# A change to a kernel

A Trainium2 kernel in raw Bass. Each change is traced through the code before it is run; then its result is given, and at the end why.

## The inputs

From the reference program:

~~~python
D_MODEL = 1024
BATCH = 1
SEQ = 2048
DEPTH = 1
DEC_BATCH = 8
DEC_SEQ = 8
PAST_LEN = 8192
PAGE_SIZE = 128
MIX_WIDTH = D_MODEL
ATT_WIDTH = MIX_WIDTH // 2
HEAD_DIM = 64
N_HEADS = ATT_WIDTH // HEAD_DIM
POOL_WIDTH = MIX_WIDTH - ATT_WIDTH
POOL_WINDOWS = (2, 4, 8, 16)
N_POOL_GROUPS = len(POOL_WINDOWS)
POOL_GROUP_DIM = POOL_WIDTH // N_POOL_GROUPS
MAX_WINDOW = max(POOL_WINDOWS)
IN_WIDTH = 3 * ATT_WIDTH + N_HEADS + POOL_WIDTH
D_FF = ((8 * D_MODEL // 3 + 127) // 128) * 128
CONV_WIDTH = 3
Q_BLOCK = 128
LN_EPS = 1e-5
ATTN_SCALE = HEAD_DIM ** -0.5
ALPHA = (2 * DEPTH) ** 0.25
BETA = (8 * DEPTH) ** -0.25
FORGET_BIAS_MIN = 3.0
FORGET_BIAS_MAX = 10.0
FORGET_W_SCALE = 0.1
NEG_INF = -1e30
kernel_name = "hymba_fox_pool_convffn_step"
~~~

The reference program's inputs, by name, type and shape:

~~~text
x_prompt: float32 [1, 2048, 1024]
x_sample: float32 [8, 8, 1024]
cache_k: float32 [1, 640, 128, 8, 64]
cache_v: float32 [1, 640, 128, 8, 64]
cache_logf: float32 [1, 640, 128, 8]
state_pool: float32 [1, 8, 15, 512]
state_conv: float32 [1, 8, 2, 5632]
page_table: int32 [8, 64]
w_in: float32 [1, 1024, 2056]
b_f: float32 [1, 8]
w_pool: float32 [1, 4, 128, 128]
pool_scale: float32 [1, 512]
w_out: float32 [1, 1024, 1024]
ln1_g: float32 [1, 1024]
ln1_b: float32 [1, 1024]
w_up: float32 [1, 1024, 5632]
b_up: float32 [1, 5632]
w_conv: float32 [1, 3, 5632]
b_conv: float32 [1, 5632]
w_down: float32 [1, 2816, 1024]
ln2_g: float32 [1, 1024]
ln2_b: float32 [1, 1024]
~~~

## The kernel

This version passes the check below. Parts that the changes do not touch are left out, as marked.

~~~python
from contextlib import ExitStack
import numpy as np
import concourse.bass as bass
from concourse import mybir
F32 = mybir.dt.float32
BF16 = mybir.dt.bfloat16
F32R = mybir.dt.float32r
I32 = mybir.dt.int32
ALU = mybir.AluOpType
ACT = mybir.ActivationFunctionType
AXX = mybir.AxisListType.X
P = 128
D = 1024
DC = D // P
SEQ = 2048
NB, NT = 8, 8
S = NB * NT
# ... lines 18 to 25 left out
FF = 2816
FC = FF // P
# ... lines 28 to 30 left out
TILES = SEQ // P
# ... lines 32 to 35 left out
TB = 512
BLOCKS = SEQ // TB
ds = bass.ds
# ... lines 39 to 53 left out
class Link:
    def __init__(self, eng, sem):
        self.eng, self.sem, self.base, self.n = eng, sem, 0, 0
    def __call__(self, ins):
        self.n += 1
        ins.then_inc(self.sem, 1)
        self.eng.wait_ge(self.sem, self.base + self.n)
    def enter(self, base):
        self.base, self.n = base, 0
def stage_project(nc, io, sc, persist):
# ... lines 64 to 67 left out
    with ExitStack() as ctx:
# ... lines 69 to 88 left out
        stored = [m.sem("stored0"), m.sem("stored1")]
# ... lines 90 to 95 left out
        def _(sp):
# ... lines 97 to 102 left out
            def load(t, buf):
                sp.wait_ge(x_read, t - 1)
                sp.dma_start(xin[:, buf, :], io["x_prompt"][0, ds(t * P, P), :]).then_inc(x_in[buf], 16)
# ... lines 106 to 125 left out
            for par in range(2):
                sp.wait_ge(stored[par], 48 * (TILES // 2))
        @block.tensor
        def _(pe):
# ... lines 130 to 159 left out
            pe.wait_ge(w_in, 16 * (1 + DC))
# ... lines 161 to 182 left out
        def _(act):
            def x_out(t, par):
                act.wait_ge(x_read, t + 1)
                nc.scalar.copy(xT[:, par, 0:4, :], ps_x[:, 0, :].rearrange("p (c t) -> p c t", c=4)).then_inc(xT_act, 1)
            def groups(i, par, dst):
                for g in range(NG):
                    n = NG * par + g
                    if n % 2 == 0:
                        act.wait_ge(proj[0], NG * i + n // 2 + 1)
                        nc.scalar.copy(dst[:, GO[g]:GO[g] + GC[g]], ps_p[:, 0, 0:GC[g]]).then_inc(prow_act, 1)
            def store(t, i, par):
                row = prow[:, par, :]
                act.wait_ge(prow_act, NG * i + (3 if par == 0 else 5))
                act.wait_ge(prow_dve, NG * i + (2 if par == 0 else 5))
                act.dma_start(io["k_prompt"][ds(t * P, P), :], row[:, AW:2 * AW]).then_inc(stored[par], 16)
                act.dma_start(io["v_prompt"][ds(t * P, P), :], row[:, 2 * AW:3 * AW]).then_inc(stored[par], 16)
                act.wait_ge(trq, t + 1)
                act.wait_ge(trk, t + 1)
                act.dma_start(sc["qkT"][:, :, ds(t * P, P)].rearrange("a p t -> p a t"),
                              qkT[:, par, :, :]).then_inc(stored[par], 16)
            x_out(0, 0)
            with act.Fori(0, TILES // 2) as i:
                for par in range(2):
                    t = 2 * i + par
                    act.wait_ge(stored[par], 48 * i)
# ... lines 208 to 218 left out
        def _(dve):
# ... lines 220 to 224 left out
            def groups(i, par, dst):
                for g in range(NG):
                    n = NG * par + g
                    if n % 2 == 1:
                        dve.wait_ge(proj[1], NG * i + n // 2 + 1)
                        nc.vector.tensor_copy(dst[:, GO[g]:GO[g] + GC[g]], ps_p[:, 1, 0:GC[g]]).then_inc(prow_dve, 1)
            x_out(0, 0)
            with dve.Fori(0, TILES // 2) as i:
                for par in range(2):
                    t = 2 * i + par
                    dve.wait_ge(stored[par], 48 * i)
# ... lines 236 to 271 left out
def stage_gates_pool(nc, io, sc, persist):
    with ExitStack() as ctx:
# ... lines 274 to 280 left out
        before = m.sb("before", [P, P])
# ... lines 282 to 304 left out
        stored = m.sem("stored")
# ... lines 306 to 310 left out
        def _(sp):
# ... lines 312 to 320 left out
            sp.dma_start(sc["aug"][:, 1, :], onerow[:, :]).then_inc(stored, 16)
            sp.dma_start(sc["aug"][:, 2, :], onerow[:, :]).then_inc(stored, 16)
            sp.wait_ge(lf_ready, 1)
            lfv = lf[:, :].rearrange("p (t h) -> p t h", h=H)
            sp.dma_start(io["logf_prompt"].rearrange("(t p) h -> p t h", p=P), lfv[:, 0:TILES, :]).then_inc(stored, 16)
            sp.dma_start(io["logf_sample"], lfv[0:S, TILES, :]).then_inc(stored, 16)
            sp.wait_ge(cs_ready, 2)
            sp.dma_start(sc["aug"][:, 0, :].rearrange("h (t p) -> t h p", p=P), cs[:, 0, :]).then_inc(stored, 16)
            sp.dma_start(sc["aug"][:, 3, :].rearrange("h (t p) -> t h p", p=P), cs[:, 1, :]).then_inc(stored, 16)
            sp.dma_start(sc["negc_s"], css[:, :]).then_inc(stored, 16)
# ... lines 331 to 335 left out
            sp.wait_ge(stored, 16 * 7)
# ... lines 337 to 339 left out
        def _(dve):
            link = Link(dve, chain)
# ... lines 342 to 351 left out
            nc.vector.scalar_tensor_tensor(lf[:, :], f, 0.0, lp[:, :], ALU.min, ALU.subtract).then_inc(lf_ready, 1)
# ... lines 353 to 359 left out
            for g in range(G):
# ... lines 361 to 365 left out
                for k in range(g + 1):
                    sh = 1 << k
                    dst, dsts = (wa, sa) if k % 2 == 0 else (wb, sb_)
# ... lines 369 to 376 left out
                nc.vector.scalar_tensor_tensor(
                    pooled[:, g % 2, SEQ:].rearrange("p (b t) -> p b t", b=NB), srcs[:, :, MAXW - 1:],
                    0.5 ** (g + 1), uTs[:, g, :, MAXW - 1:], ALU.mult, ALU.subtract).then_inc(pooled_ready, 1)
# ... lines 380 to 409 left out
def stage_attention(nc, io, sc, persist):
# ... lines 411 to 416 left out
    def blocks(n, j):
        return min(4, order[n][1] + 1 - 4 * j)
    with ExitStack() as ctx:
# ... lines 420 to 424 left out
        row = m.sb("row", [P, 2, SEQ])
# ... lines 426 to 438 left out
        stored = [m.sem("stored0"), m.sem("stored1")]
# ... lines 440 to 508 left out
        def _(dve):
            link = Link(dve, chain)
            NL = 2 * NR
            def copy_logits(i, n):
# ... lines 513 to 521 left out
                link(nc.vector.reduce_max(top[:, k:k + 1], mx[:, k, 0:parts[n]], AXX))
                nc.vector.tensor_scalar(nbias[:, k:k + 1], top[:, k:k + 1], -SCALE, None, ALU.mult)\
                    .then_inc(max_ready, 1)
            with dve.Fori(0, H // 2) as i:
                link.enter(NL * i)
                copy_logits(i, 0)
                for n in range(NR):
# ... lines 529 to 531 left out
                    for j in range(parts[n]):
                        c, w = first[n] + j, blocks(n, j) * P
# ... lines 534 to 538 left out
                    link(nc.vector.reciprocal(rec[:, k:k + 1], total[:, k:k + 1]))
                    if n in (0, TILES):
                        dve.wait_ge(stored[par], 16 * i)
# ... lines 542 to 545 left out
        def _(act):
            def store(i, par):
                act.wait_ge(o_out, NR * i + TILES * (par + 1))
                act.dma_start(sc["att"].rearrange("(t p) (h d) -> p h t d", p=P, d=HD)[:, ds(2 * i + par, 1), :, :],
                              oh[:, par, :, :].unsqueeze(1)).then_inc(stored[par], 16)
            with act.Fori(0, H // 2) as i:
                for n in range(NR):
                    k, w = n % 2, (order[n][1] + 1) * P
                    act.wait_ge(max_ready, NR * i + n + 1)
                    nc.scalar.activation(row[:, k, 0:w], row[:, k, 0:w], ACT.Exp, bias=nbias[:, k:k + 1],
                                         scale=SCALE, accum_out=total[:, k:k + 1]).then_inc(exp_done, 1)
                    if n == TILES + 2:
                        store(i, 0)
                store(i, 1)
            for par in range(2):
                act.wait_ge(stored[par], 16 * H // 2)
class Norm:
    def __init__(self, nc, m, gain, shift):
# ... lines 564 to 568 left out
        self.scaled, self.normed, self.gained = m.sem("scaled"), m.sem("normed"), m.sem("gained")
    STEPS = 7
    def vector(self, dve, link, r, n, k, rows):
        nc, mv = self.nc, self.mv
        for h in range(2):
            nc.vector.bn_stats(self.stats[0:rows, h, :], r[:, h * 512:(h + 1) * 512]) if h == 0 else \
                link(nc.vector.bn_stats(self.stats[0:rows, h, :], r[:, h * 512:(h + 1) * 512]))
        nc.vector.memset(self.spare[0:rows, :], 0.0)
        link(nc.vector.bn_aggr(mv[0:rows, k, :], self.stats[0:rows, :, :].rearrange("p a b -> p (a b)")))
        var, root, inv, t1 = (x[0:rows, k:k + 1] for x in (self.var, self.root, self.inv, self.t1))
        nc.vector.tensor_scalar(var, mv[0:rows, k, 1:2], EPS, None, ALU.add).then_inc(self.var_ready, 1)
        dve.wait_ge(self.root_ready, n + 1)
        link(nc.vector.reciprocal(inv, root))
        link(nc.vector.tensor_tensor(t1, inv, inv, ALU.mult))
        link(nc.vector.tensor_tensor(t1, t1, var, ALU.mult))
        link(nc.vector.tensor_scalar(t1, t1, -0.5, 1.5, ALU.mult, ALU.add))
        link(nc.vector.tensor_tensor(inv, inv, t1, ALU.mult))
        nc.vector.tensor_scalar(r, r, mv[0:rows, k, 0:1], inv, ALU.subtract, ALU.mult).then_inc(self.normed, 1)
    def scalar(self, act, n, k, rows):
        act.wait_ge(self.var_ready, n + 1)
        self.nc.scalar.activation(self.root[0:rows, k:k + 1], self.var[0:rows, k:k + 1], ACT.Sqrt)\
            .then_inc(self.root_ready, 1)
    def pool(self, pool, r, n, rows):
        pool.wait_ge(self.normed, n + 1)
        self.nc.gpsimd.tensor_tensor(r, r, self.gain[0:rows, :], ALU.mult).then_inc(self.scaled, 1)
        pool.wait_ge(self.scaled, n + 1)
        self.nc.gpsimd.tensor_tensor(r, r, self.shift[0:rows, :], ALU.add).then_inc(self.gained, 1)
def stage_mix(nc, io, sc, persist, sample):
    tag, rows, tiles, xsrc = ("Ds", S, 1, "x_sample") if sample else ("Dp", P, TILES, "x_prompt")
    with ExitStack() as ctx:
        m = Mem(nc, ctx, tag)
        ident = persist["ident"]
        w = m.sb("w", [P, DC, D])
        gain, shift = m.sb("gain", [P, D]), m.sb("shift", [P, D])
        norm = Norm(nc, m, gain, shift)
        att = m.sb("att", [P, 2, AW])
        xin = m.sb("xin", [P, 2, D])
        eT = m.sb("eT", [P, 2, DC, P])
        r = m.sb("r", [P, 2, D])
        rT = m.sb("rT", [P, 2, DC, P])
# ... lines 609 to 616 left out
        y_done, y_read, x_read = m.sem("y_done"), m.sem("y_read"), m.sem("x_read")
        rT_done, rT_copied = m.sem("rT_done"), m.sem("rT_copied")
        stored = [m.sem("stored0"), m.sem("stored1")]
        chain = m.sem("chain")
        def schedule(fori, step, last):
            step(0, 0, 0, False)
            if tiles > 1:
                with fori(0, tiles // 2 - 1) as i:
                    step(2 * i + 1, i, 1, True)
                    step(2 * i + 2, i + 1, 0, True)
                step(tiles - 1, tiles // 2 - 1, 1, True)
            last(tiles - 1, (tiles - 1) // 2, (tiles - 1) % 2)
        block = ctx.enter_context(nc.Block())
        @block.sync
        def _(sp):
            for c in range(DC):
# ... lines 633 to 635 left out
            def load_x(t, par):
                src = io[xsrc].rearrange("b t d -> (b t) d")
                sp.dma_start(xin[0:rows, par, :], src if sample else src[ds(t * P, P), :]).then_inc(x_in[par], 16)
            def load_att(t, par):
                if not sample:
                    sp.dma_start(att[:, par, :], sc["att"][ds(t * P, P), :]).then_inc(a_in[par], 16)
            def load_pool(t, par):
                tile = TILES if sample else t
                sp.dma_start(eT[:, par, AC:DC, 0:rows], sc["poolT"][ds(tile, 1), :, :, 0:rows]
                             .rearrange("n p g t -> (n p) g t")).then_inc(p_in[par], 16)
            for t in range(min(2, tiles)):
                load_att(t, t)
                load_x(t, t)
                load_pool(t, t)
            if tiles > 1:
                with sp.Fori(1, tiles // 2) as i:
                    for par in range(2):
# ... lines 653 to 657 left out
                        sp.wait_ge(y_read, t - 1)
                        load_x(t, par)
        @block.tensor
        def _(pe):
            pe.wait_ge(w_in, 16 * DC)
            def normed_transposes(t, par):
                pe.wait_ge(norm.gained, t + 1)
                pe.wait_ge(rT_copied, t)
                for c in range(DC):
                    last = nc.tensor.transpose(ps_r[:, c // 4, (c % 4) * P:(c % 4) * P + rows],
                                               r[0:rows, par, c * P:(c + 1) * P], ident[0:rows, 0:rows])
# ... lines 669 to 675 left out
            def step(t, i, par, previous):
                pe.wait_ge(p_in[par], 16 * i + 16)
                pe.wait_ge(a_copied, t + 1)
                if not isinstance(t, int) or t >= 2:
                    pe.wait_ge(y_read, t - 1)
                for h in range(2):
                    for c in range(DC):
                        last = nc.tensor.matmul(ps_y[0:rows, par, h, :], eT[:, par, c, 0:rows],
                                                w[:, c, h * 512:(h + 1) * 512], start=c == 0, stop=c == DC - 1)
                last.then_inc(y_done, 1)
                if not isinstance(t, int) or t < tiles - 1:
# ... lines 687 to 689 left out
            if not sample:
                att_transposes(0, 0, 0)
            schedule(pe.Fori, step, lambda t, i, par: normed_transposes(t, par))
        @block.vector
        def _(dve):
            link = Link(dve, chain)
            def step(t, i, par, previous):
                link.enter(norm.STEPS * t)
                dve.wait_ge(x_in[par], 16 * i + 16)
                dve.wait_ge(y_done, t + 1)
                dve.wait_ge(stored[par], 32 * i)
                row = r[0:rows, par, :]
                for h in range(2):
                    last = nc.vector.scalar_tensor_tensor(row[:, h * 512:(h + 1) * 512], xin[0:rows, par, h * 512:(h + 1) * 512],
                                                          ALPHA, ps_y[0:rows, par, h, :], ALU.mult, ALU.add)
                last.then_inc(y_read, 1)
                dve.wait_ge(y_read, t + 1)
                norm.vector(dve, link, row, t, par, rows)
            schedule(dve.Fori, step, lambda t, i, par: None)
        @block.gpsimd
        def _(pool):
            pool.wait_ge(g_in, 32)
            schedule(pool.Fori, lambda t, i, par, previous: norm.pool(pool, r[0:rows, par, :], t, rows),
                     lambda t, i, par: None)
        @block.scalar
        def _(act):
            def finish(t, i, par):
                act.wait_ge(rT_done, t + 1)
                act.wait_ge(stored[par], 32 * i)
                for h in range(2):
                    last = nc.scalar.copy(rT[:, par, 4 * h:4 * h + 4, 0:rows],
                                          ps_r[:, h, :].rearrange("p (c t) -> p c t", c=4)[:, :, 0:rows])
                last.then_inc(rT_copied, 1)
                act.wait_ge(rT_copied, t + 1)
                row, tile = (SEQ, TILES) if sample else (t * P, t)
                act.dma_start(sc["x1"][ds(row, rows), :], r[0:rows, par, :]).then_inc(stored[par], 16)
                act.dma_start(sc["x1T"][ds(tile, 1), :, :, 0:rows].rearrange("n p c t -> (n p) c t"),
                              rT[:, par, :, 0:rows]).then_inc(stored[par], 16)
            def att_out(t, par):
                act.wait_ge(a_done, t + 1)
                nc.scalar.copy(eT[:, par, 0:AC, :], ps_a[:, :].rearrange("p (c t) -> p c t", c=AC)).then_inc(a_copied, 1)
            def step(t, i, par, previous):
                if not isinstance(t, int) or t < tiles - 1:
                    att_out(t + 1, 1 - par)
                norm.scalar(act, t, par, rows)
                if previous:
                    finish(t - 1, i if par else i - 1, 1 - par)
            if sample:
                nc.scalar.copy(eT[:, 0, 0:AC, 0:rows], persist["attT_s"][:, :, :]).then_inc(a_copied, 1)
            else:
                att_out(0, 0)
            schedule(act.Fori, step, finish)
            for par in range(min(2, tiles)):
                act.wait_ge(stored[par], 32 * ((tiles + 1) // 2))
def stage_prepare(nc, io, sc, persist):
    with ExitStack() as ctx:
# ... lines 746 to 776 left out
        stored, q_stored = m.sem("stored"), m.sem("q_stored")
# ... lines 778 to 780 left out
        def _(sp):
            for dst, name in ((sel[:, :, :], "c_seln"), (nmask[:, :], "c_nmask"), (rowmask[:, :], "c_rowmask"),
                              (later[:, :], "c_later"), (latep[:, :], "c_latep"), (ids[:, :], "page_rows")):
                sp.dma_start(dst, io[name]).then_inc(cin, 16)
# ... lines 785 to 794 left out
            with sp.Fori(0, NB // 2) as i:
                sp.wait_ge(wT_ready, i + 1)
                sp.dma_start(sc["wT"][ds(i, 1), :, :].rearrange("a p c -> (a p) c"), wT[:, :]).then_inc(stored, 16)
            sp.wait_ge(stored, 16 * NB // 2)
# ... lines 799 to 809 left out
        def _(dve):
            link = Link(dve, chain)
# ... lines 812 to 822 left out
            for b in range(4):
                for g in range(2):
                    part = slice(b * 32, (b + 1) * 32)
                    last = nc.vector.tensor_copy(
                        qbd[part, 4 * g:4 * g + 4, :, b, :].rearrange("p s f q -> p f s q"),
                        qT[part, g, :, :].rearrange("p f (s q) -> p f s q", s=4))
# ... lines 829 to 834 left out
            for i in range(NB // 2):
# ... lines 836 to 838 left out
                link(nc.vector.reduce_sum(tot[:, :], lin[:, i % 2, :].rearrange("p (t h) -> p h t", h=H), AXX))
# ... lines 840 to 847 left out
                if i:
                    dve.wait_ge(stored, 16 * i)
# ... lines 850 to 857 left out
        def _(pe):
# ... lines 859 to 861 left out
            for g in range(2):
                for st in range(2):
# ... lines 864 to 866 left out
                    for half in range(2):
                        for hs in range(4):
                            f = 2 * (4 * st + hs) + half
                            last = nc.tensor.matmul(out[32 * hs:32 * hs + 32, :], qT[0:32, g, f, :], kT[:, g, f, :],
                                                    start=False, stop=half == 1, skip_group_check=True)
# ... lines 872 to 890 left out
class Decode:
# ... lines 892 to 895 left out
        self.nc, self.io, self.sc, self.persist = nc, io, sc, persist
# ... lines 897 to 912 left out
        sem = m.sem
# ... lines 914 to 923 left out
    def consts(self, sp):
        for dst, name in ((self.sel[:, :, :], "c_sel"), (self.lsel[:, :, :], "c_lsel"), (self.osel[:, :, :], "c_osel"),
                          (self.ids[:, :], "page_ids")):
            sp.dma_start(dst, self.io[name]).then_inc(self.cin, 16)
    def load_seq(self, sp, s, i2, sp_):
# ... lines 929 to 931 left out
        sp.dma_start(self.qbd[:, sp_, :, :], self.sc["qbd"][ds(s, 1), :, :].rearrange("a p (f c) -> (a p) f c", f=16))\
            .then_inc(self.seq_in[sp_], 16)
        sp.dma_start(self.vnew[:, sp_, :], self.sc["vgrp"][ds(s, 1), :, :].rearrange("a t c -> (a t) c"))\
            .then_inc(self.seq_in[sp_], 16)
        sp.dma_start(self.wT[:, sp_, :], self.sc["wT"][ds(i2, 1), :, sp_ * 2048:(sp_ + 1) * 2048]
                     .rearrange("a p c -> (a p) c")).then_inc(self.seq_in[sp_], 16)
    def load_k(self, sp, s, u, buf):
        n = self.UN * s + u
        _, pages = self.nc.values_load_multi_w_load_instructions(
            self.ids[0:1, ds(4 * n, 4)], engines=(mybir.EngineType.SP,), min_val=0, max_val=NPOOL - 1)
        sp.wait_ge(self.k_turned, n + 1)
        for j in range(4):
            sp.dma_start(self.kin[:, buf, j, :], self.io["cache_k"][ds(pages[j], 1), :, :].rearrange("a t c -> (a t) c"))\
                .then_inc(self.k_in[buf], 16)
    def load_v(self, sp, s, u, buf):
        n = self.UN * s + u
        _, pages = self.nc.values_load_multi_w_load_instructions(
            self.ids[0:1, ds(4 * n, 4)], engines=(mybir.EngineType.SP,), min_val=0, max_val=NPOOL - 1)
        sp.wait_ge(self.pv_done, self.PARTS * s + u)
        for j in range(4):
            sp.dma_start(self.vin[32 * j:32 * j + 32, buf, :, :],
                         self.io["cache_v"][ds(pages[j], 1), :, :].rearrange("a (b t) c -> (a t) b c", b=4))\
# ... lines 954 to 974 left out
    def maximum(self, dve, s, sp_):
        nc, lg = self.nc, self.logits
        dve.wait_ge(self.exp_done, self.PARTS * s)
        nc.vector.tensor_copy(lg[:, sp_, :, NPG * 32:], self.persist["snew"][:, ds(s, 1), :, :]
# ... lines 979 to 998 left out
    def finish_dve(self, dve, s, sp_):
# ... lines 1000 to 1008 left out
        for hh in range(2):
            part = slice(64 * hh, 64 * hh + 64)
            last = nc.vector.tensor_copy(self.persist["attT_s"][part, :, ds(NT * s, NT)],
                                         self.ps_t[part, 2 * P + 16:2 * P + 80].rearrange("p (c e) -> p c e", c=AC)
                                         [:, :, NT * hh:NT * hh + NT])
        last.then_inc(self.out_dve, 1)
    def exp(self, act, s, u, par, sp_):
# ... lines 1016 to 1018 left out
        for st in range(2):
            last = self.nc.scalar.activation(self.ecur[:, par, st, :], self.logits[:, sp_, st, ds(u * P, P)], ACT.Exp,
                                             bias=self.nbias[:, sp_, st:st + 1], scale=SCALE,
                                             accum_out=self.sums[:, sp_, st, ds(u + 1, 1)])
# ... lines 1023 to 1033 left out
    def copy_s(self, act, s, u, par, sp_):
# ... lines 1035 to 1037 left out
        self.nc.scalar.copy(self.logits[:, sp_, :, ds(u * P, P)],
# ... lines 1039 to 1041 left out
    def qk(self, pe, s, u, par, sp_):
# ... lines 1043 to 1045 left out
        for st in range(2):
            out = self.ps_s[:, par, st * P:(st + 1) * P]
            nc.tensor.matmul(out, self.sel[:, st, :], self.wT[:, sp_, ds(u * P, P)], start=True, stop=False,
                             skip_group_check=True)
            for half in range(2):
                for hs in range(4):
                    f = 2 * (4 * st + hs) + half
                    last = nc.tensor.matmul(out[32 * hs:32 * hs + 32, :], self.qbd[:, sp_, f, :], self.kt[:, par, f, :],
                                            start=False, stop=half == 1, skip_group_check=True)
# ... lines 1055 to 1062 left out
    def pv(self, pe, s, u, turn, buf, par):
# ... lines 1064 to 1066 left out
        for b in range(4):
            for st in range(2):
                row = 64 * st + 32 * (b % 2)
                last = nc.tensor.matmul(self.ps_o[row:row + 32, 0:2 * P], self.pt[:, par, st, b, :],
# ... lines 1071 to 1108 left out
def stage_decode(nc, io, sc, persist):
    with ExitStack() as ctx:
# ... lines 1111 to 1134 left out
        def _(sp):
# ... lines 1136 to 1140 left out
            def v_step(half, s, u, turn, buf, par, sp_):
                if half == 1:
# ... lines 1143 to 1146 left out
            run(sp.Fori, k_step, v_step, boundary)
        @block.vector
        def _(dve):
# ... lines 1150 to 1153 left out
            def v_step(half, s, u, turn, buf, par, sp_):
                if half == 1:
# ... lines 1156 to 1162 left out
            run(dve.Fori, lambda s, u, turn, buf, par, sp_: d.turn_k(dve, s, u, turn, buf, par), v_step, boundary)
        @block.scalar
        def _(act):
            def v_step(half, s, u, turn, buf, par, sp_):
                if half == 0:
# ... lines 1168 to 1171 left out
            run(act.Fori, lambda s, u, turn, buf, par, sp_: d.copy_s(act, s, u, par, sp_), v_step, boundary)
        @block.tensor
        def _(pe):
# ... lines 1175 to 1177 left out
            def v_step(half, s, u, turn, buf, par, sp_):
                if half == 0:
# ... lines 1180 to 1186 left out
                    d.maximum_pe(pe, s)
                    if not isinstance(s, int) or s + 1 < NB:
                        d.seq_ready(pe, s + 1, i2 + sp_, 1 - sp_)
                    d.new_tokens_pe(pe, s, sp_)
            run(pe.Fori, lambda s, u, turn, buf, par, sp_: d.qk(pe, s, u, par, sp_), v_step, boundary)
def stage_ffn(nc, io, sc, persist, sample):
    tag, seqs, T, blocks, tiles, rows, y = ("Fs", NB, NT, 1, 1, S, "y_sample") if sample else \
        ("Fp", 1, TB, BLOCKS, TB // P, P, "y_prompt")
    N = seqs * T
    NP = max(N, P)
    state = "conv_sample" if sample else "conv_prompt"
    sweeps = 1 if sample else 2
# ... lines 1199 to 1205 stand in the diff
        norm = Norm(nc, m, gain, shift)
        x_hi, x_lo = m.sb("x_hi", [P, DC, N], F32R), m.sb("x_lo", [P, DC, N], F32R)
        r = m.sb("r", [P, ST, D])
        raw = m.sb("raw", [P, RAW, D])
        w_hi, w_lo = m.sb("w_hi", [P, 2, D], F32R), m.sb("w_lo", [P, 2, D], F32R)
        coef = m.sb("coef", [P, 2, 2, 5])
        h = m.sb("h", [P, 2, 2, seqs, 2 + T])
        cv = m.sb("cv", [P, 2, 2, N])
        g_hi, g_lo = m.sb("g_hi", [P, FC, NP], F32R), m.sb("g_lo", [P, FC, NP], F32R)
        hist = m.sb("hist", [P, FC, 2, seqs, 2])
        zero, spare = m.sb("zero", [P, 1]), m.sb("spare", [P, 1])
        ps_u = m.ps("u", [P, 2, 2, 512])
        ps_y = m.ps("y", [P, 2, 2, 512])
        g_in, x_in, r_in, s_in = m.sem("g_in"), m.sem("x_in"), m.sem("r_in"), m.sem("s_in")
        raw_in = [m.sem(f"raw_in{i}") for i in range(RAW)]
        coef_in = [m.sem("coef_in0"), m.sem("coef_in1")]
        lo_done, w_used, up_out, conv_read, tails = (m.sem(n) for n in ("lo_done", "w_used", "up_out", "conv_read", "tails"))
        hi_done, x_hi_done, x_lo_done = m.sem("hi_done"), m.sem("x_hi_done"), m.sem("x_lo_done")
        halos, gate_ready, gelu_done = m.sem("halos"), m.sem("gate_ready"), m.sem("gelu_done")
        prod_ready, g_hi_done, g_lo_done = m.sem("prod_ready"), m.sem("g_hi_done"), m.sem("g_lo_done")
# ... lines 1226 to 1236 stand in the diff
                    body(2 * j + par, FC * b + (2 * j + par), UNITS * b + (4 * j + 2 * par), j, par)
        block = ctx.enter_context(nc.Block())
        @block.sync
        def _(sp):
            sp.dma_start(gain[:, :], io["ln2_g"].partition_broadcast(P).rearrange("p a d -> p (a d)")).then_inc(g_in, 16)
            sp.dma_start(shift[:, :], io["ln2_b"].partition_broadcast(P).rearrange("p a d -> p (a d)")).then_inc(g_in, 16)
            if sample:
                sp.dma_start(hist[:, :, :, :, :], io["state_conv_t"]).then_inc(s_in, 16)
            def load_up(f, gv, unit, q):
                sp.wait_ge(lo_done, unit + 1)
                sp.dma_start(raw[:, q, :], io["w_up_t"][ds(f, 1), :, gv, :, :].rearrange("f p c k -> (f p) (c k)"))\
                    .then_inc(raw_in[q], 16)
            def load_down(f, unit, q):
                sp.wait_ge(lo_done, unit + 1)
# ... lines 1251 to 1262 stand in the diff
                                 .rearrange("f p g k -> (f p) g k")).then_inc(coef_in[par], 16)
                    for gv in range(2):
                        q = (2 * (1 - par) + gv) % RAW
                        load_up(f + 1, gv, unit + 2 + gv, q)
                with sp.Fori(0, FC // 2 - 1) as j:
                    for par in range(2):
                        chunk(2 * j + par, FC * b + (2 * j + par), UNITS * b + (4 * j + 2 * par), j, par)
                chunk(FC - 2, FC * b + FC - 2, UNITS * b + UP - 4, FC // 2 - 1, 0)
                sp.wait_ge(conv_read, FC * b + FC)
# ... lines 1272 to 1277 stand in the diff
                        for i in range(ST):
                            src = sc["x1"][SEQ:SEQ + S, :] if sample else sc["x1"][ds(TB * b + (ST * w + i) * P, P), :]
                            sp.dma_start(r[0:rows, i, :], src).then_inc(r_in, 16)
                for gv in range(2):
                    load_up(0, gv, UNITS * b + UNITS + gv, gv)
            over_blocks(sp, body)
            sp.wait_ge(tails, 2 + FC * blocks)
            sp.dma_start(io[state], hist[:, :, :, :, :]).then_inc(state_out, 16)
            sp.wait_ge(state_out, 16)
            sp.wait_ge(stored, 16 * tiles * blocks)
        @block.tensor
        def _(pe):
            def product(out, a_hi, a_lo, b_hi, b_lo, first, last):
# ... lines 1291 to 1300 stand in the diff
                        for c in range(DC):
                            cols = slice(c * P, (c + 1) * P)
                            last = product(ps_u[:, par, gv, 0:N], w_hi[:, gv, cols], w_lo[:, gv, cols],
                                           x_hi[:, c, :], x_lo[:, c, :], c == 0, c == DC - 1)
                        last.then_inc(w_used, 1)
                over_chunks(pe, b, chunk)
                for w in range(sweeps):
                    for f in range(FC):
                        unit = UNITS * b + (UP + w * FC + f)
                        s = (w * FC + f) % 2
                        pe.wait_ge(lo_done, unit + (RAW + 1))
                        if w == 0:
                            pe.wait_ge(g_lo_done, FC * b + f + 1)
# ... lines 1314 to 1321 stand in the diff
                        last.then_inc(w_used, 1)
            if sample:
                pe.wait_ge(padded, 2)
            over_blocks(pe, body)
        @block.scalar
        def _(act):
            def hi(unit, q, s, turn):
                act.wait_ge(raw_in[q], 16 * turn + 16)
                act.wait_ge(w_used, unit + 1)
                nc.scalar.copy(w_hi[:, s, :], raw[:, q, :]).then_inc(hi_done, 1)
# ... lines 1332 to 1341 stand in the diff
                    act.wait_ge(coef_in[par], 16 * (FC // 2 * b + j) + 16)
                    for gv in range(2):
                        act.wait_ge(w_used, unit + (2 + gv + 1))
                        nc.scalar.activation(h[:, par, gv, :, 2:2 + T], ps_u[:, par, gv, 0:N].rearrange("p (s t) -> p s t", s=seqs),
                                             ACT.Identity, bias=coef[:, par, gv, 0:1]).then_inc(up_out, 1)
                        ahead = 2 * par + gv + 2
                        per = 1 if RAW == 4 else 2
                        hi(unit + (2 + gv), ahead % RAW, gv, TURNS * b + per * j + ahead // RAW)
                    act.wait_ge(gate_ready, n + 1)
                    nc.scalar.activation(cv[:, par, 0, :], cv[:, par, 0, :], ACT.Gelu_apprx_tanh).then_inc(gelu_done, 1)
# ... lines 1352 to 1404 stand in the diff
                            if tap == 0:
# ... lines 1406 to 1415 stand in the diff
                    nc.vector.tensor_tensor(cv[:, par, 0, :], cv[:, par, 0, :], cv[:, par, 1, :], ALU.mult).then_inc(prod_ready, 1)
                over_chunks(dve, b, chunk)
                def residual(w):
                    done = sweeps * b + (w + 1)
                    dve.wait_ge(r_in, 16 * ST * done)
                    dve.wait_ge(w_used, 2 + UNITS * b + UP + (w + 1) * FC)
                    for i in range(ST):
                        for half in range(2):
# ... lines 1424 to 1430 stand in the diff
                    norm.vector(dve, norm_link, r[0:rows, i, :], n, i, rows)
                for k in range(sweeps * FC):
                    if k == FC:
                        residual(0)
# ... lines 1435 to 1440 stand in the diff
            over_blocks(dve, body)
        @block.gpsimd
        def _(pool):
            if sample:
                pool.wait_ge(s_in, 16)
            else:
                nc.gpsimd.memset(hist[:, :, :, :, :], 0.0).then_inc(hist_ready, 1)
                pool.wait_ge(hist_ready, 1)
            pool.wait_ge(g_in, 32)
# ... lines 1450 to 1456 stand in the diff
                    pool.wait_ge(conv_read, n + 1)
                    pool.wait_ge(tails, n + 2)
                    absorb()
                    nc.gpsimd.tensor_copy(h[:, par, :, :, 0:2], kept).then_inc(halos, 1)
                    pool.wait_ge(halos, n + 1)
                    pool.wait_ge(up_out, 4 + 2 * n + 2)
                    absorb()
                    nc.gpsimd.tensor_copy(kept, h[:, par, :, :, T:T + 2]).then_inc(tails, 1)
                    pool.wait_ge(tails, 2 + n + 1)
                    pool.wait_ge(prod_ready, n + 1)
                    absorb()
                    part_hi = g_hi[:, ds(f, 1), 0:N].rearrange("p a n -> p (a n)")
                    nc.gpsimd.tensor_copy(part_hi, cv[:, par, 0, :]).then_inc(g_hi_done, 1)
                    pool.wait_ge(g_hi_done, n + 1)
                    absorb()
# ... lines 1472 to 1480 stand in the diff
    c = {}
    f = np.float32
    c["c_ident"] = np.eye(P, dtype=f)
    c["c_upto"] = (r[:, None] <= r[None, :]).astype(f)
    c["c_before"] = ((r[:, None] % H == r[None, :] % H) & (r[:, None] // H < r[None, :] // H)).astype(f)
    q = np.arange(S)
    c["c_uptos"] = ((q[:, None] // NT == q[None, :] // NT) & (q[:, None] <= q[None, :])).astype(f)
    t = np.arange(MAXW)
    wins = 2 ** (np.arange(G) + 1)
    c["c_cnt"] = np.broadcast_to(wins[:, None] / np.minimum(t[None, :] + 1, wins[:, None]), (P, G, MAXW)).astype(f).copy()
    c["c_later"] = (r[:, None] > r[None, :]).astype(f)
    c["c_latep"] = ((r[:, None] // NPG == r[None, :] // NPG) & (r[:, None] > r[None, :])).astype(f)
# ... lines 1493 to 1508 left out
def lay_out_ffn(a):
    f32 = np.ascontiguousarray
    cols = np.stack([a["b_up"][0]] + [a["w_conv"][0, j] for j in range(3)] + [a["b_conv"][0]])
    return {"w_up_t": f32(a["w_up"][0].reshape(DC, P, 2, FC, P).transpose(3, 1, 2, 0, 4)),
            "coef_t": f32(cols.reshape(5, 2, FC, P).transpose(2, 3, 1, 0)),
            "state_conv_t": f32(a["state_conv"][0].reshape(NB, 2, 2, FC, P).transpose(4, 3, 2, 0, 1))}
# ... lines 1515 to 1541 left out
OUTPUTS = {"y_prompt": (SEQ, D), "y_sample": (S, D), "k_prompt": (SEQ, AW), "v_prompt": (SEQ, AW),
           "logf_prompt": (SEQ, H), "pool_prompt": (MAXW - 1, PW), "conv_prompt": (P, FC, 2, 1, 2),
           "k_sample": (S, AW), "v_sample": (S, AW), "logf_sample": (S, H),
           "pool_sample": (NB, MAXW - 1, PW), "conv_sample": (P, FC, 2, NB, 2)}
SCRATCH = {"qkT": (2 * AC, P, SEQ), "q_s": (S, AW), "aug": (H, 4, SEQ), "negc_s": (S, H),
           "poolT": (TILES + 1, P, G, P), "att": (SEQ, AW), "x1": (SEQ + S, D), "x1T": (TILES + 1, P, DC, P),
# ... lines 1548 to 1564 left out
    io = {name: nc.dram_tensor(name, x.shape, mybir.dt.from_np(x.dtype), kind="ExternalInput").ap()
          for name, x in arrays.items()}
# ... lines 1567 to 1578 left out
~~~

## The check

Each version is built for the chip and then run in the instruction-level simulator with its race detector on. The run must end, and the outputs must be finite and agree with the reference within bounds. A version can fail by a data race, a semaphore race, a deadlock, NaN or inf, wrong values, a read of memory that it has not written, or a refusal by the build. The simulator fills memory that was never written with NaN and refuses most reads of bytes that still belong to an earlier tile. The race detector takes semaphore waits and drains, with what follows from them, as order. Queue order serves between TensorE's matmuls and transposes, except in the row-tile case below; on another engine it does not order a compute instruction's write after an earlier compute instruction's read, whatever the distance. It also counts as data races, when nothing orders them, two engines on one PSUM bank and 32-partition quadrant, reads included; two matmuls from different row tiles of one tiling mode into one bank and quadrant; and two Pool instructions in which different Q7 cores both read or both write the same 16 partitions, the cores being counted from each operand's start partition. A wait on an engine's compute instruction covers its earlier compute instructions. Most reads of SBUF or PSUM bytes last written under another tensor's name are refused, padding included.

## Change 1, to the kernel above

~~~diff
--- before.py
+++ after.py
@@ -1199,7 +1199,8 @@
     ST = min(2, tiles)
     UP, UNITS = 2 * FC, 2 * FC + sweeps * FC
     RAW = 4 if UNITS % 4 == 0 else 2
-    NORM_AT, STORE_AT = (FC + 1, FC + 4), FC + 8
+    NORM_AT = (FC + 1, FC + 4)
+    X_LOAD_AT, X_SPLIT_AT = 7, (13, 15, 17, 19)
     with ExitStack() as ctx:
         m = Mem(nc, ctx, tag)
         gain, shift = m.sb("gain", [P, D]), m.sb("shift", [P, D])
@@ -1226,11 +1227,10 @@
         y_read, stored, chain, norm_chain = m.sem("y_read"), m.sem("stored"), m.sem("chain"), m.sem("norm_chain")
         hist_ready, state_out, padded = m.sem("hist_ready"), m.sem("state_out"), m.sem("padded")
         def over_blocks(eng, body):
-            if blocks == 1:
-                body(0)
-            else:
-                with eng.Fori(0, blocks) as b:
-                    body(b)
+            if blocks > 1:
+                with eng.Fori(0, blocks - 1) as b:
+                    body(b, True)
+            body(blocks - 1, False)
         def over_chunks(eng, b, body):
             with eng.Fori(0, FC // 2) as j:
                 for par in range(2):
@@ -1251,12 +1251,13 @@
                 sp.dma_start(raw[:, q, :], io["w_down"][0, f * P:(f + 1) * P, :]).then_inc(raw_in[q], 16)
             for gv in range(2):
                 load_up(0, gv, gv, gv)
-            def body(b):
-                sp.wait_ge(w_used, 2 + UNITS * b)
+            def load_x(b):
                 for k in range(tiles):
                     tile = TILES if sample else tiles * b + k
                     sp.dma_start(x_lo[:, :, k * P:k * P + rows].bitcast(F32), sc["x1T"][ds(tile, 1), :, :, 0:rows]
                                  .rearrange("n p c t -> (n p) c t")).then_inc(x_in, 16)
+            load_x(0)
+            def body(b, more):
                 def chunk(f, n, unit, j, par):
                     sp.wait_ge(conv_read, n + 1)
                     sp.dma_start(coef[:, par, :, :], io["coef_t"][ds(f, 1), :, :, :]
@@ -1272,6 +1273,9 @@
                 sp.dma_start(coef[:, 1, :, :], io["coef_t"][FC - 1]).then_inc(coef_in[1], 16)
                 for k in range(sweeps * FC):
                     load_down(k % FC, UNITS * b + UP + k, (UP + k) % RAW)
+                    if more and k == X_LOAD_AT:
+                        sp.wait_ge(w_used, 2 + UNITS * b + UP)
+                        load_x(b + 1)
                     if k % FC == FC // 2:
                         w = k // FC
                         sp.wait_ge(stored, 16 * ST * (sweeps * b + w))
@@ -1291,10 +1295,9 @@
                 nc.tensor.matmul(out, a_hi, b_hi, start=first, stop=False)
                 nc.tensor.matmul(out, a_hi, b_lo, start=False, stop=False)
                 return nc.tensor.matmul(out, a_lo, b_hi, start=False, stop=last)
-            def body(b):
+            def body(b, more):
                 def chunk(f, n, unit, j, par):
                     pe.wait_ge(x_lo_done, DC // 2 * (b + 1))
-                    pe.wait_ge(y_read, 2 * tiles * b)
                     for gv in range(2):
                         pe.wait_ge(lo_done, unit + (RAW + gv + 1))
                         pe.wait_ge(up_out, 2 * n + gv + 1)
@@ -1314,8 +1317,8 @@
                         for i in range(ST):
                             k = ST * w + i
                             for half in range(2):
-                                if f == 0 and w == 1:
-                                    pe.wait_ge(y_read, 2 * tiles * b + 2 * i + half + 1)
+                                if f == 0:
+                                    pe.wait_ge(y_read, 4 + 2 * tiles * b + 4 * (w - 1) + 2 * i + half + 1)
                                 cols, toks = slice(half * 512, (half + 1) * 512), slice(k * P, (k + 1) * P)
                                 last = product(ps_y[:, i, half, :], g_hi[:, f, toks], g_lo[:, f, toks],
                                                w_hi[:, s, cols], w_lo[:, s, cols], f == 0, f == FC - 1)
@@ -1332,10 +1335,12 @@
             TURNS = UNITS // RAW
             for gv in range(2):
                 hi(gv, gv, gv, 0)
-            def body(b):
+            def round_x(b, c):
                 act.wait_ge(x_in, 16 * tiles * (b + 1))
-                for c in range(0, DC, 2):
-                    nc.scalar.copy(x_hi[:, c:c + 2, :], x_lo[:, c:c + 2, :].bitcast(F32)).then_inc(x_hi_done, 1)
+                nc.scalar.copy(x_hi[:, c:c + 2, :], x_lo[:, c:c + 2, :].bitcast(F32)).then_inc(x_hi_done, 1)
+            for c in range(0, DC, 2):
+                round_x(0, c)
+            def body(b, more):
                 def chunk(f, n, unit, j, par):
                     act.wait_ge(conv_read, n + 1)
                     act.wait_ge(tails, n + 1)
@@ -1352,53 +1357,48 @@
                 over_chunks(act, b, chunk)
                 def root(w, i):
                     norm.scalar(act, tiles * b + (ST * w + i), i, rows)
-                def store(w):
-                    for i in range(ST):
-                        k = ST * w + i
-                        act.wait_ge(norm.gained, tiles * b + k + 1)
-                        dst = io[y] if sample else io[y][ds(TB * b + k * P, P), :]
-                        act.dma_start(dst, r[0:rows, i, :]).then_inc(stored, 16)
                 for k in range(sweeps * FC):
                     ahead = UP + k + 2
                     hi(UNITS * b + ahead, ahead % RAW, k % 2, TURNS * b + ahead // RAW)
                     if k in NORM_AT:
                         root(0, NORM_AT.index(k))
-                    if k == STORE_AT:
-                        store(0)
+                    if more and k in X_SPLIT_AT:
+                        round_x(b + 1, 2 * X_SPLIT_AT.index(k))
                 for i in range(ST):
                     root(sweeps - 1, i)
-                store(sweeps - 1)
             over_blocks(act, body)
         @block.vector
         def _(dve):
             link, norm_link = Link(dve, chain), Link(dve, norm_chain)
-            for sem, n in ((lo_done, RAW), (w_used, 2), (up_out, 4), (conv_read, 2), (tails, 2)):
+            for sem, n in ((lo_done, RAW), (w_used, 2), (up_out, 4), (conv_read, 2), (tails, 2), (y_read, 4)):
                 nc.vector.memset(zero[:, :], 0.0).then_inc(sem, n)
                 dve.wait_ge(sem, n)
             if sample:
                 nc.vector.memset(g_hi[:, :, N:NP].bitcast(F32), 0.0).then_inc(padded, 1)
                 nc.vector.memset(g_lo[:, :, N:NP].bitcast(F32), 0.0).then_inc(padded, 1)
-            STEPS = 2
+            STEPS = 4
             def lo(unit, q, s):
                 dve.wait_ge(hi_done, unit + 1)
                 nc.vector.tensor_tensor(w_lo[:, s, :], raw[:, q, :], w_hi[:, s, :].bitcast(F32), ALU.subtract).then_inc(lo_done, 1)
             for gv in range(2):
                 lo(gv, gv, gv)
-            def body(b):
-                for c in range(0, DC, 2):
-                    dve.wait_ge(x_hi_done, DC // 2 * b + c // 2 + 1)
-                    part = x_lo[:, c:c + 2, :]
-                    nc.vector.tensor_tensor(part, part.bitcast(F32), x_hi[:, c:c + 2, :].bitcast(F32), ALU.subtract)\
-                        .then_inc(x_lo_done, 1)
+            def rest_of_x(b, c):
+                dve.wait_ge(x_hi_done, DC // 2 * b + c // 2 + 1)
+                part = x_lo[:, c:c + 2, :]
+                nc.vector.tensor_tensor(part, part.bitcast(F32), x_hi[:, c:c + 2, :].bitcast(F32), ALU.subtract)\
+                    .then_inc(x_lo_done, 1)
+            for c in range(0, DC, 2):
+                rest_of_x(0, c)
+            def body(b, more):
                 def chunk(f, n, unit, j, par):
+                    link.enter(STEPS * n)
                     for gv in range(2):
                         lo(unit + (2 + gv), (2 * par + gv + 2) % RAW, gv)
-                    link.enter(STEPS * n)
-                    dve.wait_ge(up_out, 4 + 2 * n + 2)
-                    dve.wait_ge(halos, n + 1)
-                    dve.wait_ge(g_lo_done, n)
-                    for tap in range(3):
-                        for gv in range(2):
+                        dve.wait_ge(up_out, 4 + 2 * n + gv + 1)
+                        if gv == 0:
+                            dve.wait_ge(halos, n + 1)
+                            dve.wait_ge(g_lo_done, n)
+                        for tap in range(3):
                             src = h[:, par, gv, :, tap:tap + T]
                             dst = cv[:, par, gv, :].rearrange("p (s t) -> p s t", s=seqs)
                             w = coef[:, par, gv, 1 + tap:2 + tap]
@@ -1406,10 +1406,10 @@
                                 last = nc.vector.tensor_scalar(dst, src, w, coef[:, par, gv, 4:5], ALU.mult, ALU.add)
                             else:
                                 last = nc.vector.scalar_tensor_tensor(dst, src, w, dst, ALU.mult, ALU.add)
-                            if tap == 2 and gv == 0:
-                                last.then_inc(gate_ready, 1)
-                        if tap < 2:
-                            link(last)
+                            if tap < 2:
+                                link(last)
+                        if gv == 0:
+                            last.then_inc(gate_ready, 1)
                     last.then_inc(conv_read, 1)
                     dve.wait_ge(conv_read, 2 + n + 1)
                     dve.wait_ge(gelu_done, n + 1)
@@ -1424,7 +1424,7 @@
                             part = r[0:rows, i, half * 512:(half + 1) * 512]
                             nc.vector.scalar_tensor_tensor(part, part, ALPHA, ps_y[0:rows, i, half, :],
                                                            ALU.mult, ALU.add).then_inc(y_read, 1)
-                    dve.wait_ge(y_read, 2 * ST * done)
+                    dve.wait_ge(y_read, 4 + 2 * ST * done)
                 def rows_normed(w, i):
                     n = tiles * b + (ST * w + i)
                     norm_link.enter(norm.STEPS * n)
@@ -1435,6 +1435,8 @@
                     lo(UNITS * b + (UP + k + 2), (UP + k + 2) % RAW, k % 2)
                     if k in NORM_AT:
                         rows_normed(0, NORM_AT.index(k))
+                    if more and k in X_SPLIT_AT:
+                        rest_of_x(b + 1, 2 * X_SPLIT_AT.index(k))
                 residual(sweeps - 1)
                 for i in range(ST):
                     rows_normed(sweeps - 1, i)
@@ -1450,7 +1452,7 @@
             pool.wait_ge(tails, 2)
             def absorb():
                 nc.gpsimd.tensor_tensor(spare[:, :], zero[:, :], zero[:, :], ALU.add)
-            def body(b):
+            def body(b, more):
                 def chunk(f, n, unit, j, par):
                     kept = hist[:, ds(f, 1), :, :, :].rearrange("p a g s t -> p (a g) s t")
                     pool.wait_ge(g_lo_done, n)
@@ -1472,9 +1474,11 @@
                     nc.gpsimd.tensor_tensor(g_lo[:, ds(f, 1), 0:N].rearrange("p a n -> p (a n)"), cv[:, par, 0, :],
                                             part_hi.bitcast(F32), ALU.subtract).then_inc(g_lo_done, 1)
                 over_chunks(pool, b, chunk)
-                for w in range(sweeps):
-                    for i in range(ST):
-                        norm.pool(pool, r[0:rows, i, :], tiles * b + (ST * w + i), rows)
+                for k in range(tiles):
+                    row = r[0:rows, k % ST, :]
+                    norm.pool(pool, row, tiles * b + k, rows)
+                    pool.wait_ge(norm.gained, tiles * b + k + 1)
+                    pool.dma_start(io[y] if sample else io[y][ds(TB * b + k * P, P), :], row).then_inc(stored, 16)
             over_blocks(pool, body)
 def constants():
     r = np.arange(P)
~~~

### Trace

1. Hunks in order.
- Constants: `STORE_AT` goes; `X_LOAD_AT = 7` and `X_SPLIT_AT = (13, 15, 17, 19)` come.
- `over_blocks`: loop over `blocks - 1`, then a static last body with `more=False`.
- SP: `load_x(0)` ahead of the body; `load_x(b + 1)` at k = 7 behind a `w_used` wait (x_lo, x_in).
- PE: the per-chunk `y_read` wait goes; a `y_read` wait at f == 0 of each sweep (ps_y).
- ACT: `round_x` split out (x_lo, x_hi, x_hi_done); `store` goes.
- DVE: initial list gains `(y_read, 4)`, a further memset of `zero`; `STEPS` 2 to 4; `rest_of_x`; tap loops become gv-outer; y_read targets +4.
- Pool: body signature; output DMAs of r move to Pool's queue (gained, stored).

2. Constants, prompt: FC = 22, UP = 44, sweeps = 2, UNITS = 88, RAW = 4, tiles = 4, ST = 2, blocks = 4. Sample: UNITS = 66, RAW = 2, one body call with b = 0. The prompt's loop gives b = 0, 1, 2 and then the int 3, so the block count still holds.

3. Does early `load_x(b + 1)` overwrite x_lo under a reader? SP waits `w_used >= 2 + 88b + 44`, that is all 44 up units of block b after DVE's starting 2. PE's matmuls follow `x_lo_done`, which follows ACT's read and DVE's in-place write. All old accesses are ordered. Can SP hang there? At k = 7 `load_down` already needed lo_done 88b+52, so lo of unit 88b+47, whose hi needed w_used 88b+48, above 88b+46. The wait is already met.

4. ACT at k = 13, 15, 17, 19 waits `x_in >= 64(b+2)` and writes x_hi. PE's reads of x_hi ended before the load was issued. DVE waits `x_hi_done >= 4(b+1) + c//2 + 1`; PE of block b+1 waits x_lo_done 4(b+2). Four increments per block match, with the first four issued before the body.

5. PE's y_read targets: w = 0, b = 0 gives 1 to 4, met by the starting 4. For b = 1, w = 0, i = 0, half = 0: 4+8-4+1 = 9, the fifth residual, which is the last reader of that bank. For b = 0, w = 1: 5 to 8, the first sweep's residuals. Sample waits for 1 and 2. The removed chunk wait guarded no ps_u bank, because ps_u is guarded by `up_out >= 2n + gv + 1`. DVE's own wait 4 + 4·done matches.

6. Tap reorder: links are two per gv, 4 per chunk, equal to STEPS. Coef: ACT's `coef_in` wait precedes its first up_out, which DVE awaits. cv[par, 1] is rewritten after `g_lo_done >= n`, already waited for in gv = 0. `lo(unit + 3)` now stands after the gv 0 taps; these need up_out 4+2n+1, halos n+1 and g_lo_done n, none of which needs that lo. ACT's hi(unit + 3) waits only on raw_in and PE. No cycle appears. `conv_read` on gv 1's last tap covers gv 0's reads.

7. Pool stores: `pool.wait_ge(norm.gained, ...)` stands before the DMA, and the shift addition carries that increment. Reload of r waits `stored`: 32 at b = 0, k = 33, when only two DMAs have been issued; the third needs the reloaded rows. The sum cannot be met early. A plain SBUF-to-DRAM DMA from GpSimd is a legal path by the Trainium skill's DMA page. DVE's rewrite of mv and inv two tiles on is ordered through stored and r_in.

8. The initial list: `(tails, 2), (y_read, 4)` with `nc.vector.memset(zero[:, :], 0.0).then_inc(sem, n)`. Each pass writes the same `zero` tile. Who else touches `zero`? Pool's `absorb`: `nc.gpsimd.tensor_tensor(spare[:, :], zero[:, :], zero[:, :], ALU.add)`.
Before the change, tails was the last pair, so `pool.wait_ge(tails, 2)` covered every memset. Now a sixth memset follows DVE's own wait for tails 2. Does Pool wait for anything past it before its first absorb?

9. Pool's waits in order: hist_ready 1 (its own memset; s_in 16 in sample), g_in 32 (SP DMAs issued first, without waits), tails 2 (fifth memset), then chunk n = 0: g_lo_done 0, conv_read 1 (the starting 2 suffices), tails 2. Then `absorb()` reads `zero`. None is an increment made at or after the sixth memset. The first one that depends on DVE's work past the sixth memset, up_out 4+2, comes only after this absorb and the halo copy.

10. The reverse direction: does the sixth memset wait for Pool's read? Before it DVE waits only for increments of its own, tails 2 being the last. So a DVE write of `zero` and a Pool read of the same [128, 1] bytes have no order either way. That the value is 0.0 both times does not matter to a detector of order. The Trainium skill's overview states that engines run independently and synchronize only through semaphores, so nothing implicit helps. The race stands in both the prompt and the sample stage, on every schedule.

11. Weighing: x prefetch, y_read counts, tap order and Pool stores all close on their waits. No hang is met earlier. The one fault is the appended `(y_read, 4)` memset, unordered against Pool's first `absorb` read of `zero`. The forecast is a data race reported at the start of the FFN stage.

Verdict before the run: it fails with a data race (chance of passing: 5 in 100).

### Result

The version failed with a data race.

~~~text
RaceCondition: Single-core race (core 0)
READ(Fp_zero) without proper synchronization with prior op WRITE(Fp_zero) which is DVE instruction #1928, but this READ is only synchronized with DVE instructions through #1927.
Prior Instruction I-12056 : DVE Memset out=[dt.float32@Fp_zero_set:[[1, 128], [1, 1]]] mode=Const constant=0  update:S[Fp_y_read]+=4
Current Instruction I-12884 :  PL TensorTensor wait:S[Fp_tails]>=R[Pool_tmp_12881] out=[dt.float32@Fp_spare_set:[[1, 128], [1, 1]]] in=[dt.float32@Fp_zero_set:[[1, 128], [1, 1]], dt.float32@Fp_zero_set:[[1, 128], [1, 1]]] op=AluOpType.add 
~~~

## Trying a fix

Steps 8 to 11 found this. Write #1928, I-12056, is the sixth `zero` memset, `Fp_y_read` +4; Pool's I-12884 is `absorb`, ordered only through #1927, the `tails` memset. Putting `(y_read, 4)` before `(tails, 2)` makes Pool's existing wait cover all six memsets, in both FFN stages.

~~~diff
--- before.py
+++ after.py
@@ -1371,5 +1371,5 @@
         def _(dve):
             link, norm_link = Link(dve, chain), Link(dve, norm_chain)
-            for sem, n in ((lo_done, RAW), (w_used, 2), (up_out, 4), (conv_read, 2), (tails, 2), (y_read, 4)):
+            for sem, n in ((lo_done, RAW), (w_used, 2), (up_out, 4), (conv_read, 2), (y_read, 4), (tails, 2)):
                 nc.vector.memset(zero[:, :], 0.0).then_inc(sem, n)
                 dve.wait_ge(sem, n)
~~~

With `tails` last, `pool.wait_ge(tails, 2)` stands behind every write of `zero`. All starting counts stay the same, and each memset is waited for by DVE itself, so no cycle arises. Nothing new is allocated. The remaining risk is a second fault that the early race hid, in the x prefetch, the static last block or the output DMAs on Pool's queue; their counts close on paper, so a pass is likely. Chance of passing: 88 in 100.

The patched version passed the check.

The run confirms that the prompt and sample FFN stages pass with the reordered list; the patched version was not run on a chip. The patch cures the fault with real order and gives up no part of the change. A Pool wait for `y_read` 4 before its first `absorb()` would also do. The hunks of the change passed together, so none is proven alone.

## Why change 1 failed

The deciding rule is the check's: semaphore waits give order, and a wait on an engine's compute instruction covers its earlier compute instructions, not a later one. Before the change `(tails, 2)` stood last in DVE's list, so Pool's `pool.wait_ge(tails, 2)` covered every memset of `zero`.

On a chip the printed code shows no damage. The fifth memset has completed, the sixth writes 0.0 over 0.0, and `absorb` writes its sum to `spare`, which no printed line reads. Only the checker objects; a chip was not run.

The trace in hindsight. Steps 8 and 9 decided it, and both hold: they compare the last memset with the last DVE increment that Pool awaits before its first `absorb()`.

The patched version keeps the x prefetch, the `y_read` targets, the tap order and Pool's stores, so its pass agrees with steps 3 to 7 in the simulator. Step 10's claim for the sample stage follows from the same code, but the message names only `Fp_zero`; no run showed the race in the sample stage.

To carry over. When an entry is appended to a startup list whose passes all write one shared tile, check that every other engine's read of that tile is ordered after the last pass, not only after a former last one. A wait for that pass's increment or for that of a later compute instruction of the same engine gives that order, directly or through a chain of waits.
